# A change to a kernel

A Trainium2 kernel in raw Bass. Each change is traced through the code before it is run; then its result is given, and at the end why.

## The inputs

From the reference program:

~~~python
D_MODEL = 1024
BATCH = 1
SEQ = 1024
DEPTH = 1
DEC_BATCH = 1
DEC_SEQ = 1024
PAST_LEN = 128
MIX_W = D_MODEL
POOL_W = MIX_W // 2
N_POOL = 4
POOL_GROUP = POOL_W // N_POOL
POOL_WINDOWS = (2, 4, 8, 16)
HEAD_DIM = 64
N_HEADS = (MIX_W - POOL_W) // HEAD_DIM
N_KV = 2
GROUP = N_HEADS // N_KV
Q_W = N_HEADS * HEAD_DIM
KV_W = N_KV * HEAD_DIM
IN_W = POOL_W + Q_W + 2 * KV_W
AX_DIM = HEAD_DIM // 2
ROPE_THETA = 10000.0
GRID_W = 64
Q_BLOCK = 128
D_FF = ((8 * D_MODEL // 3 + 255) // 256) * 256
PLE_DIM = 256
EPS = 1e-6
kernel_name = "hybrid_pool_gqa_axial_encoder"
_drawn_inputs = setup_inputs
def setup_inputs(seed: int = 0) -> dict:
    key = jax.random.key(seed)
    ks = jax.random.split(key, 24)
    f32 = jnp.float32
    def nrm(k, shape, scale):
        return jax.random.normal(k, shape, f32) * scale
    def gain(k, shape):
        return 1.0 + 0.05 * jax.random.normal(k, shape, f32)
    return {
        "x_prompt": nrm(ks[0], (BATCH, SEQ, D_MODEL), 1.0),
        "x_sample": nrm(ks[1], (DEC_BATCH, DEC_SEQ, D_MODEL), 1.0),
        "p_prompt": nrm(ks[2], (DEPTH, BATCH, SEQ, PLE_DIM), 1.0),
        "p_sample": nrm(ks[3], (DEPTH, DEC_BATCH, DEC_SEQ, PLE_DIM), 1.0),
        "ln_mix_pre": gain(ks[4], (DEPTH, D_MODEL)),
        "ln_mix_post": gain(ks[5], (DEPTH, D_MODEL)),
        "w_in": nrm(ks[6], (DEPTH, D_MODEL, IN_W), D_MODEL ** -0.5),
        "pool_w": nrm(ks[7], (DEPTH, N_POOL, POOL_GROUP, POOL_GROUP), POOL_GROUP ** -0.5),
        "pool_scale": gain(ks[8], (DEPTH, POOL_W)),
        "q_norm": gain(ks[9], (DEPTH, HEAD_DIM)),
        "k_norm": gain(ks[10], (DEPTH, HEAD_DIM)),
        "w_out": nrm(ks[11], (DEPTH, MIX_W, D_MODEL), MIX_W ** -0.5),
        "ln_ffn_pre": gain(ks[12], (DEPTH, D_MODEL)),
        "ln_ffn_post": gain(ks[13], (DEPTH, D_MODEL)),
        "w_gate": nrm(ks[14], (DEPTH, D_MODEL, D_FF), D_MODEL ** -0.5),
        "w_up": nrm(ks[15], (DEPTH, D_MODEL, D_FF), D_MODEL ** -0.5),
        "w_down": nrm(ks[16], (DEPTH, D_FF, D_MODEL), D_FF ** -0.5),
        "w_ple_proj": nrm(ks[17], (DEPTH, PLE_DIM, D_MODEL), PLE_DIM ** -0.5),
        "w_ple_gate": nrm(ks[18], (DEPTH, D_MODEL, D_MODEL), D_MODEL ** -0.5),
        "b_ple_gate": nrm(ks[19], (DEPTH, D_MODEL), 0.02),
    }
def setup_inputs(seed=0):
    import zlib
    import numpy as np
    out = dict(_drawn_inputs(seed))
    spreads = {}
    factors = {'q_norm': 8.0, 'k_norm': 8.0, 'b_ple_gate': 29.053}
    for name, (base, spread) in spreads.items():
        noise = np.random.default_rng([zlib.crc32(name.encode()), seed]).standard_normal(out[name].shape)
        drawn = base * np.exp(spread * noise) if base else spread * noise
        out[name] = __import__('jax').numpy.asarray(drawn.astype(out[name].dtype))
    for name, factor in factors.items():
        out[name] = (out[name] * factor).astype(out[name].dtype)
    return out
~~~

## The kernel

This version passes the check below. Parts that the changes do not touch are left out, as marked.

~~~python
import itertools
from collections import namedtuple
from contextlib import ExitStack
import numpy as np
import concourse.bass as bass
from concourse import mybir
F32 = mybir.dt.float32
F32R = mybir.dt.float32r
BF16 = mybir.dt.bfloat16
ALU = mybir.AluOpType
ACT = mybir.ActivationFunctionType
AX = mybir.AxisListType
P = 128
D = 1024
SEQ = 1024
NSEQ = 2
KT = D // P
NT = SEQ // P
# ... lines 19 to 34 left out
CH = 512
NCH = NSEQ * SEQ // CH
NP = 7
# ... lines 38 to 42 left out
NJ = DFF // P // 2
# ... lines 44 to 56 left out
UNITS = ffn_units()
NU = len(UNITS)
NST = NU * NP
LASTP = len(DPART) - 1
FIRST_OF = {u.fill: u.n for u in reversed(UNITS)}
NG = NJ
# ... lines 63 to 67 left out
EV_OUT = tuple(evict_counts(k) for k in range(3))
# ... lines 69 to 77 left out
FILL_USE = {}
USES = []
for _f in (0, 5):
    FILL_USE[_f] = len(USES)
    USES += [("piece", 0)] * (NP * len(fill_pieces(_f)))
    if _f == 5:
        POST_SQ = len(USES)
        USES += [("piece", 0)] * KT
# ... lines 86 to 92 stand in the diff
def hi_landed(slot, uses):
    return 16 * len(range(slot, uses, 3))
class Signal:
    def __init__(self, sem, start=0):
        self.sem, self.base, self.count = sem, start, 0
    def by(self, ins, n=1):
        ins.then_inc(self.sem, n)
# ... lines 100 to 105 left out
    last = NSEQ * NH - 1
# ... lines 107 to 125 left out
def encoder_layer(nc, x, p, ident_d, cos_d, sin_d, edge_d, g_mix_pre, g_mix_post, w_in, pool_w,
# ... lines 127 to 135 left out
    x2_d = nc.dram_tensor("x2_turned", (NSEQ, P, KT, SEQ), F32, kind="Internal").ap()
    top = ExitStack()
    with top:
        def sem(name):
            return top.enter_context(nc.semaphore(name))
        def sb(stack, name, shape, dt=F32):
            return stack.enter_context(nc.sbuf_tensor(name, shape, dt))
        ps = top.enter_context(nc.psum_tensor("ps", [P, 8, 512], F32))
        pair = lambda b: ps[:, b:b + 2, :].rearrange("p b n -> p (b n)")
# ... lines 145 to 239 left out
        reg = sb(s_reg, "reg", [P, KG, NP, 2, CH], F32R)
        sb(s_reg, "reg_rest", [P, 2 * CH])
        s_reg.close()
        s_acc = ExitStack()
        sb(s_acc, "reg_front", [P, 3 * NP * 2 * CH])
# ... lines 245 to 264 stand in the diff
        fhi = sb(two, "fhi", [P, 3, 2, CH], F32R)
        ws = sb(two, "ws", [P, 2, 2, CH])
        ring = sb(two, "ring", [P, 3, 2, 2, CH], F32R)
        ev = sb(two, "ev", [P, 3, 2, CH])
        g11 = sb(two, "g11", [P, CH])
        stg = sb(two, "stg", [P, 3, 2 * CH])
        sumsq = sb(two, "sumsq", [P, SEQ])
# ... lines 272 to 274 left out
        rnorm = sb(two, "rnorm", [P, SEQ])
        two.close()
        S = {n: sem(n) for n in (
# ... lines 278 to 289 left out
            "t_done", "g11_out", "ev_out0", "ev_out1", "ev_out2", "f_hi", "f_lo", "raw_w2", "f_sq",
            "sum_split", "sum_done", "sum_root", "x2_scaled", "x2_sum", "x2_out", "ple_in0", "ple_in1",
            "xr_in0", "xr_in1", "p_in", "pp_turned", "pp_hi", "pp_split", "g_hi", "g_split", "gate_done",
            "proj_done", "sig_done", "prod_done", "y_ready", "y_turned", "y_out", "y_st0", "y_st1",
            "x2_hi", "x2_split", "x2_free", "fb_in", "xb_in0", "xb_in1", "sq_done0", "fx_done",
# ... lines 295 to 300 stand in the diff
                 **{f"pl_out{b}": (f"xa_in{b}", 16 * NT) for b in range(2)}}
        def on(name):
            return S[later[name][0]]
        def at_least(name, n):
            return on(name), later[name][1] + n
# ... lines 306 to 318 left out
                    raw_block(u, 0, 1), sum_block(u, 1), raw_block(u, 1, 1))[i]
        def half_landed(u, m):
            h = 2 * u.n + m
# ... lines 322 to 327 stand in the diff
            if k < 6:
                return wraw[:, k // 2, k % 2 * D:(k % 2 + 1) * D]
            return ws[:, k - 6].rearrange("p x n -> p (x n)")
        def ctraw(n):
            return stg[:, n % 2]
        block = top.enter_context(nc.Block())
        @block.sync
        def _(sp):
            def const(dst, src):
                sp.dma_start(dst, src).then_inc(consts_in, 16)
# ... lines 338 to 453 left out
            def stage_in(use, src):
                if use >= 3:
                    kind, n = USES[use - 3]
                    if kind == "piece":
                        sp.wait_ge(S["stg_free"], PIECES[use - 2])
                    else:
                        sp.wait_ge(S["x2_out"], 16 * (n + 1))
                dst = stg[:, use % 3, 0:src.shape[1] * src.shape[2]]
                sp.dma_start(dst.rearrange("p (k n) -> p k n", n=src.shape[2]), src)\
                    .then_inc(S[f"stg_in{use % 3}"], 16)
# ... lines 464 to 474 left out
            def forms_landed(f):
# ... lines 476 to 480 left out
                for k in range(3):
                    sp.wait_ge(*at_least(f"fhi_out{k}", hi_landed(k, HI_USES * (NG * s + pairs))))
            def ff_rows(u, at, forms, e):
                return fff_d[u.seq, :, at:at + forms, u.j, e, :]
            def hi_out(u, r):
# ... lines 486 to 489 left out
                else:
                    sp.wait_ge(S["f_lo"], 4 * n + 4)
                at, forms, e = ((0, 1, 0), (3, 2, 0), (1, 2, 0), (5, 2, 0), (5, 2, 1))[r]
                src = fhi[:, slot] if forms == 2 else fhi[:, slot, 0:1]
                sp.dma_start(ff_rows(u, at, forms, e), src.bitcast(F32)).then_inc(on(f"fhi_out{slot}"), 16)
            def lo_out(u, r):
                n = NG * u.seq + u.j
                sp.wait_ge(S["f_lo"], 4 * n + r + 1)
                if r == 0:
# ... lines 499 to 504 stand in the diff
                             ev[:, tile]).then_inc(S[f"ev_out{tile}"], 16)
            def norm_in(u, i):
                if 1 <= u.j <= 3 and i in (0, 2, 4) and 3 * (u.j - 1) + i // 2 < KT:
                    n = 3 * (u.j - 1) + i // 2
                    if n == 0:
                        for k in range(3):
                            sp.wait_ge(S[f"ev_out{k}"], 16 * EV_OUT[k][FIRST_OF[5]])
                    stage_in(POST_SQ + n, f_d[0, :, n, :].rearrange("p (t n) -> p t n", t=2))
                if 6 <= u.j <= 9:
# ... lines 514 to 517 left out
                    if i in (2, 5):
                        sp.wait_ge(S["x2_sum"], n + 1)
                        sp.dma_start(x2_d[0, :, n, :], stg[:, (POST_X2 + 2 * n) % 3, :]).then_inc(S["x2_out"], 16)
# ... lines 521 to 557 left out
            for u in UNITS:
                for i in range(NP):
# ... lines 560 to 577 left out
                    if u.down and u.part == LASTP and i == 6:
                        f_out(u, 2, "a_end", 0, 0)
                    if i == 1 and u.n + 1 < NU:
                        weights_in(UNITS[u.n + 1], 1)
                    if i == 5 and u.n + 2 < NU:
# ... lines 583 to 588 stand in the diff
                            if m == 0 and f % 5:
                                forms_landed(f)
                            fill_in(f, m)
# ... lines 592 to 622 stand in the diff
                s, n = divmod(m, KT)
# ... lines 624 to 653 stand in the diff
        @block.gpsimd
        def _(pool):
            step = Signal(S["step_g"])
            def go(ins):
                step.by(ins)
                pool.wait_ge(step.sem, step.value)
                alone(pool)
            nc.gpsimd.memset(chan[:], 0.0).then_inc(S["pads_set"], 1)
            stage_end(pool)
            def windows(job):
# ... lines 664 to 667 left out
                if job >= NH:
                    pool.wait_ge(*at_least("chan_in", 16 * (grp + 1)))
# ... lines 670 to 728 left out
            def sums(u, which):
                n = u.n
                s0, s1 = sum_block(u, 0), sum_block(u, 1)
                if which == 0:
# ... lines 733 to 735 left out
                    ins = nc.gpsimd.tensor_tensor(s0, raw_block(u, 0, 0), raw_block(u, 1, 0), ALU.subtract)
                elif which == 1:
# ... lines 738 to 741 left out
                    ins = nc.gpsimd.tensor_tensor(s1, raw_block(u, 1, 1), s0, ALU.subtract)
                elif which == 2:
                    ins = nc.gpsimd.tensor_tensor(raw_block(u, 1, 0), raw_block(u, 1, 0), raw_block(u, 1, 1),
                                                  ALU.add)
                else:
                    pool.wait_ge(S["w_split"], NP * n + 2)
                    ins = nc.gpsimd.tensor_tensor(s1, raw_block(u, 0, 1), s1, ALU.subtract)
                ins.then_inc(S["w_sums"], 1)
            def forms_of(u, which):
                n = NG * u.seq + u.j
                if which == 0:
                    pool.wait_ge(S["ff_done"], 4 * n + 3)
                    ins = nc.gpsimd.tensor_tensor(ev[:, 1, 1], ev[:, 1, 0], ev[:, 2, 0], ALU.subtract)
                elif which == 1:
                    pool.wait_ge(S["t_done"], 4 * n + 1)
                    ins = nc.gpsimd.tensor_tensor(ev[:, 2, 0], ev[:, 2, 0], g11[:], ALU.subtract)
                elif which == 2:
                    pool.wait_ge(S["t_done"], 4 * n + 2)
                    ins = nc.gpsimd.tensor_tensor(ev[:, 2, 1], ev[:, 1, 0], ev[:, 2, 0], ALU.subtract)
                else:
                    pool.wait_ge(S["ff_done"], 4 * n + 4)
                    pool.wait_ge(S["t_done"], 4 * n + 3)
                    ins = nc.gpsimd.tensor_tensor(ev[:, 0, 1], ev[:, 0, 0], ev[:, 2, 1], ALU.subtract)
# ... lines 765 to 812 left out
                nc.gpsimd.tensor_tensor(fb[:, n], fb[:, n], xb[:, n % 2], ALU.add).then_inc(S["fx_done"], 1)
        @block.tensor
        def _(pe):
            def mm(out, lhs, rhs, start, stop):
                return nc.tensor.matmul(out, lhs, rhs, start=start, stop=stop)
            def turn(out, src):
                return nc.tensor.transpose(out, src, ident[:])
# ... lines 820 to 977 left out
            def turn_back(n, which):
# ... lines 979 to 984 left out
                src = (x1, h2)[which]
# ... lines 986 to 1018 left out
            def token_sums(t, src, bank):
                for e in range(2):
                    last = mm(ps[:, bank, :], ones[:], src[:, e, :], e == 0, e == 1)
                last.then_inc(S["sum_done"], 1)
# ... lines 1023 to 1029 left out
            for u in UNITS:
                for i in range(NP):
                    if not u.down and u.seq == 1 and u.j == 4 and i in (3, 6):
                        pe.wait_ge(S["b_sum"], u.n + 1)
                        pe.wait_ge(S["sum_split"], 1 + (i == 6))
                        token_sums(i == 6, sumhl, 2 + (i == 6))
                    if not u.down and u.seq == 1 and u.j == 5 and i == 1:
                        pe.wait_ge(S["sum_root"], 1)
                    if u.n or i >= 2:
                        product(u, i)
# ... lines 1040 to 1085 stand in the diff
                        for r, (a, e) in enumerate(((0, 0), (0, 1), (1, 0))):
                            last = mm(ps[:, 4 + t, :], psp[:, m % 2, a, k * P:(k + 1) * P],
# ... lines 1088 to 1102 stand in the diff
            copy = lambda out, src, **k: nc.scalar.activation(out, src, ACT.Copy, **k)
            def root(out, sums, n):
                return nc.scalar.activation(out, sums, ACT.Sqrt, bias=eps[:, 0:1], scale=1.0 / n)
            act.wait_ge(S["first_in"], 32)
# ... lines 1107 to 1110 left out
            def square(n):
# ... lines 1112 to 1116 left out
                root(small[:, s:s + 1], small[:, s:s + 1], D).then_inc(S["x_root"], 1)
# ... lines 1118 to 1267 left out
            def fill_hi(f, i):
# ... lines 1269 to 1278 left out
                for n, (k, size) in enumerate(fill_pieces(f)):
                    use = FILL_USE[f] + i * len(fill_pieces(f)) + n
# ... lines 1281 to 1285 left out
            def silu(u, which):
                n = NG * u.seq + u.j
                if which == 0:
# ... lines 1289 to 1292 left out
                    out, src = g11[:], ps[:, 0, :]
# ... lines 1294 to 1297 left out
            def ff_hi(u, r):
                n = NG * u.seq + u.j
                use = HI_USES * n + r
                slot = use % 3
                act.wait_ge(*at_least(f"fhi_out{slot}", hi_landed(slot, use)))
                if use >= 3 and (use - 3) % HI_USES < 4:
                    act.wait_ge(S["f_lo"], 4 * ((use - 3) // HI_USES) + (use - 3) % HI_USES + 1)
                if r == 0:
                    act.wait_ge(S["ff_done"], 4 * n + 1)
                    copy(fhi[:, slot, 0], g11[:]).then_inc(S["f_hi"], 1)
# ... lines 1308 to 1311 left out
            def middle(u):
                act.wait_ge(S["step_done"], NP * u.n + 1)
                act.wait_ge(S["d_end"], u.n)
                act.wait_ge(S["ev_out0"], 16 * EV_OUT[0][u.n])
# ... lines 1316 to 1321 stand in the diff
                    act.wait_ge(S[f"stg_in{use % 3}"], 16 * (use // 3 + 1))
                    nc.scalar.activation(stg[:, use % 3, :], stg[:, use % 3, :], ACT.Square).then_inc(S["f_sq"], 1)
                if u.j == 5 and i == 0:
                    act.wait_ge(S["sum_done"], 2)
                    root(rnorm[:], pair(2), D).then_inc(S["sum_root"], 1)
# ... lines 1327 to 1346 left out
            for st in range(-2, NST + 1):
                u, i = UNITS[min(max(st, 0) // NP, NU - 1)], st % NP
                inside = 0 <= st < NST
# ... lines 1350 to 1367 left out
                if inside and u.down and u.part == 0 and i == 5:
                    act.wait_ge(S["step_done"], NP * u.n + 5)
                    copy(acc[:, acc_at(u, 1)].rearrange("p x n -> p (x n)"), pair(0)).then_inc(S["a_end"], 1)
                if inside and not u.down and u.seq == 1:
                    norm_step(u, i)
                for f in (0, 5):
# ... lines 1374 to 1434 stand in the diff
            step = Signal(S["step_v"])
            V = nc.vector
            def go(ins):
                step.by(ins)
                dve.wait_ge(step.sem, step.value)
# ... lines 1440 to 1589 left out
            def fill_lo(fill, i):
                pieces = fill_pieces(fill)
                for n, (k, size) in enumerate(pieces):
                    use = FILL_USE[fill] + i * len(pieces) + n
# ... lines 1594 to 1597 left out
                    dve.sem_inc(S["stg_free"], 1)
# ... lines 1599 to 1603 left out
                V.tensor_tensor(flat(ev[:, 0]), flat(ev[:, 0]), pair(2), ALU.add).then_inc(S["b_sum"], 1)
# ... lines 1605 to 1632 left out
                V.tensor_tensor(flat(out), flat(t), pair(0), ALU.add).then_inc(S["a_end"], 1)
# ... lines 1634 to 1646 left out
                V.tensor_tensor(flat(out), flat(base), pair(4), ALU.add).then_inc(S["c_end"], 1)
# ... lines 1648 to 1660 left out
                V.tensor_tensor(flat(out), flat(base), pair(6), ALU.add).then_inc(S["d_end"], 1)
# ... lines 1662 to 1667 left out
                    dve.sem_inc(S["a_end"], 1)
# ... lines 1669 to 1671 left out
            def ff_lo(u, r):
# ... lines 1673 to 1675 left out
                if r == 0:
                    dve.wait_ge(S["t_done"], 4 * n + 2)
                    V.tensor_tensor(g11[:].bitcast(F32R), g11[:], f(fhi[:, slot, 0]), ALU.subtract)\
                        .then_inc(S["f_lo"], 1)
                    return
                src = flat(ev[:, (1, 2, 0)[r - 1]])
                dve.wait_ge(S["t_done"], 4 * n + (3, 4, 4)[r - 1])
                out = src.bitcast(F32R)
                if r == 3:
                    use = HI_USES * n + 4
                    dve.wait_ge(*at_least(f"fhi_out{use % 3}", hi_landed(use % 3, use)))
                    dve.wait_ge(S["f_lo"], 4 * n + 2)
                    out = flat(fhi[:, use % 3])
                V.tensor_tensor(out, src, f(flat(fhi[:, slot])), ALU.subtract).then_inc(S["f_lo"], 1)
            def sum_halves(t, out):
# ... lines 1691 to 1696 stand in the diff
                    if n < KT:
                        use = POST_SQ + n
                        dve.wait_ge(S["f_sq"], n + 1)
                        if n == 0:
                            go(V.tensor_copy(sumsq[:], stg[:, use % 3, :]))
                        else:
                            go(V.tensor_tensor(sumsq[:], sumsq[:], stg[:, use % 3, :], ALU.add))
                        dve.sem_inc(S["stg_free"], 1)
                if u.j == 4 and i in (1, 4):
                    if i == 4:
                        dve.wait_ge(S["sum_done"], 1)
                    sum_halves(i == 4, sumhl)
                if u.j == 5 and 1 <= i <= 4:
                    dve.wait_ge(S["sum_root"], 1)
                    r = rnorm[:, (i - 1) * 256:i * 256]
                    go(V.reciprocal(r, r))
                if 6 <= u.j <= 9 and i in (1, 4):
                    n = 2 * (u.j - 6) + (i == 4)
                    use = POST_X2 + 2 * n
# ... lines 1716 to 1733 left out
            for st in range(-2, NST + 1):
                u, i = UNITS[min(max(st, 0) // NP, NU - 1)], st % NP
                inside = 0 <= st < NST
# ... lines 1737 to 1761 left out
                if inside and not u.down and i == 6:
                    gated(u, 2)
                if inside and not u.down and u.seq == 1:
                    norm_step(u, i)
                for fill in (0, 5):
# ... lines 1767 to 1782 stand in the diff
                dve.wait_ge(S["sig_done"], m + 1)
                dve.wait_ge(S["proj_done"], m + 1)
                V.tensor_tensor(t, t, pair(4), ALU.mult).then_inc(S["prod_done"], 1)
                dve.wait_ge(S["prod_done"], m + 1)
                if s == 0:
                    dve.wait_ge(S[f"xr_in{n % 2}"], 16 * (n // 2 + 1))
# ... lines 1789 to 1836 stand in the diff
    row, col = (t // GRID_W).astype(np.float32), (t % GRID_W).astype(np.float32)
    ax = HD // 2
    inv = (1.0 / (np.float32(ROPE_THETA) ** (np.arange(0, ax, 2, dtype=np.float32) / np.float32(ax))))
# ... lines 1840 to 1874 left out
~~~

## The check

Each version is built for the chip and then run in the instruction-level simulator with its race detector on. The run must end, and the outputs must be finite and agree with the reference within bounds. A version can fail by a data race, a semaphore race, a deadlock, NaN or inf, wrong values, a read of memory that it has not written, or a refusal by the build. The simulator fills memory that was never written with NaN and refuses most reads of bytes that still belong to an earlier tile.

## Change 1, to the kernel above

~~~diff
--- before.py
+++ after.py
@@ -86,7 +86,7 @@
         POST_X2 = len(USES)
         USES += [("row", n) for n in range(KT) for _ in range(2)]
 PLE_USE = len(USES)
-USES += [("piece", 0)] * KT
+USES += [("piece", 0)] * (2 + KT)
 PIECES = tuple(itertools.accumulate([0] + [kind == "piece" for kind, _ in USES]))
 FILL_PIECE = {0: 0, 5: NP * len(fill_pieces(0))}
 HI_USES = 5
@@ -245,20 +245,31 @@
         acc = sb(s_acc, "acc", [P, 8, 2, CH])
         s_acc.close()
         s_ple = ExitStack()
-        x2r = sb(s_ple, "x2r", [P, KT, 2, SEQ], F32R)
+        x2h = sb(s_ple, "x2h", [P, KT - 3, SEQ], F32R)
+        xr = sb(s_ple, "xr", [P, 2, SEQ])
+        x2l = sb(s_ple, "x2l", [P, KT - 3, SEQ], F32R)
+        x2e = sb(s_ple, "x2e", [P, 2, SEQ], F32R)
+        x2f = sb(s_ple, "x2f", [P, 3, 2, SEQ], F32R)
+        sumsq2 = sb(s_ple, "sumsq2", [P, SEQ])
+        fb = sb(s_ple, "fb", [P, KT, SEQ])
+        x2o_0 = sb(s_ple, "x2o_0", [P, 2, SEQ], F32R)
         graw = sb(s_ple, "graw", [P, 2, KT * P])
-        praw = sb(s_ple, "praw", [P, 2, 2 * P])
-        gsp = sb(s_ple, "gsp", [P, 2, 2, KT * P], F32R)
-        psp = sb(s_ple, "psp", [P, 2, 2, 2 * P], F32R)
+        x2o_1 = sb(s_ple, "x2o_1", [P, 2, SEQ], F32R)
+        s_xw = ExitStack()
+        xw = sb(s_xw, "xw", [P, 3, SEQ])
+        s_xw.close()
+        s_hl = ExitStack()
+        plehl = sb(s_hl, "plehl", [P, 2, 2, CH], F32R)
+        s_hl.close()
+        xb = sb(s_ple, "xb", [P, 2, SEQ])
+        sqb = sb(s_ple, "sqb", [P, SEQ])
         ptok = sb(s_ple, "ptok", [P, NT, PLE])
         pturn = sb(s_ple, "pturn", [P, 2, 2, SEQ], F32R)
         sig = sb(s_ple, "sig", [P, 2, SEQ])
         yrow = sb(s_ple, "yrow", [P, 2, NT, P])
-        xr = sb(s_ple, "xr", [P, 2, SEQ])
-        fb = sb(s_ple, "fb", [P, KT, SEQ])
-        xb = sb(s_ple, "xb", [P, 2, SEQ])
-        sqb = sb(s_ple, "sqb", [P, SEQ])
-        plehl = sb(s_ple, "plehl", [P, 2, 2, CH], F32R)
+        psp = sb(s_ple, "psp", [P, 2, 2, 2 * P], F32R)
+        praw = sb(s_ple, "praw", [P, 2, 2 * P])
+        gsp = sb(s_ple, "gsp", [P, 2, 2, KT * P], F32R)
         s_ple.close()
         sb(two, "reg_all", [P, KG * NP * 2 * CH + 2 * CH])
         wraw = sb(two, "wraw", [P, 3, 4 * CH])
@@ -295,6 +306,8 @@
             "pads_set", "u_st0", "u_st1", "q_st0", "q_st1")}
         later = {**{f"op_in{i}": (f"strip_in{i}", 32) for i in range(NP)}, "fhi_out0": ("strip_in7", 32),
                  "fhi_out1": ("x1_stored", 16 * NSEQ * NT), "fhi_out2": ("xa_in0", 32 * NT),
+                 **{f"pr_in{b}": (f"q_st{b}", 24 * NT) for b in range(2)},
+                 "ps_hi": ("c_hi", NSEQ * NT), "ps_split": ("c_split", NSEQ * NT),
                  "chan_in": ("pw_raw", 16), "q_back": ("first_in", 32),
                  **{f"ct_in{b}": (f"u_st{b}", 8 * NT) for b in range(2)},
                  **{f"at_out{b}": (f"q_st{b}", 8 * NT) for b in range(2)},
@@ -322,6 +335,12 @@
             return S[f"raw_w{h % 3}"], sum(16 * (2 if UNITS[v // 2].down else 4) for v in range(h % 3, h + 1, 3))
         def acc_at(u, block):
             return 4 * u.q + block
+        def x2_half(s, k, e):
+            if s and k >= 3:
+                return x2_half(0, k - 3, e)
+            if s:
+                return (x2o_0, x2o_1, x2e)[k][:, e]
+            return x2f[:, k, e] if k < 3 else (x2h, x2l)[e][:, k - 3]
         def strip_place(k):
             return strips[:, k]
         def out_place(k):
@@ -499,6 +518,44 @@
                     sp.dma_start(ff_rows(u, 0, 1, 1), g11[:].unsqueeze(1)).then_inc(S["g11_out"], 16)
                 else:
                     sp.dma_start(ff_rows(u, (0, 3, 1)[r], 2, 1), ev[:, r]).then_inc(S[f"ev_out{r}"], 16)
+            def ahead_in(n, src):
+                use = PLE_USE + n
+                if n < 3:
+                    sp.wait_ge(*at_least(f"fhi_out{n}", hi_landed(n, HI_USES * NG * NSEQ)))
+                    sp.wait_ge(S["f_lo"], 4 * NG * NSEQ)
+                else:
+                    sp.wait_ge(S["stg_free"], PIECES[use - 2])
+                dst = xw[:, use % 3].rearrange("p (k n) -> p k n", n=src.shape[2])
+                sp.dma_start(dst, src).then_inc(S[f"stg_in{use % 3}"], 16)
+            def gate_tile(m):
+                n = m % KT
+                return w_pgate[:, n * P:(n + 1) * P].rearrange("(k p) n -> p k n", p=P)
+            def x2_row_in(k):
+                if k == 0:
+                    sp.wait_ge(S["x2_out"], 16 * KT)
+                ahead_in(2 + k, x2_d[0, :, k, :].rearrange("p (t n) -> p t n", t=2))
+            def gate_in(m):
+                if m < 4:
+                    sp.wait_ge(S["w_split"], NP * (NU - 1))
+                else:
+                    sp.wait_ge(S["g_split"], m - 1)
+                sp.dma_start(graw[:, m % 2].rearrange("p (k n) -> p k n", n=P), gate_tile(m))\
+                    .then_inc(S[f"ple_in{m % 2}"], 16)
+            def proj_in(m):
+                n = m % KT
+                if m < 2:
+                    sp.wait_ge(S["g11_out"], 16 * NG * NSEQ)
+                else:
+                    sp.wait_ge(*at_least("ps_split", m - 1))
+                sp.dma_start(praw[:, m % 2].rearrange("p (k n) -> p k n", n=P),
+                             w_proj[:, n * P:(n + 1) * P].rearrange("(k p) n -> p k n", p=P))\
+                    .then_inc(on(f"pr_in{m % 2}"), 16)
+            def tokens_in(s):
+                if s:
+                    sp.wait_ge(S["pp_turned"], 1)
+                else:
+                    sp.wait_ge(S["w_split"], NST)
+                sp.dma_start(ptok[:], p[s * NT:(s + 1) * NT].rearrange("t p n -> p t n")).then_inc(S["p_in"], 16)
             def f_out(u, tile, done, row, half):
                 sp.wait_ge(S[done], u.n + 1)
                 sp.dma_start(f_d[u.seq, :, row + 2 * u.q:row + 2 * u.q + 2, half * CH:(half + 1) * CH],
@@ -583,6 +640,20 @@
                         weights_in(UNITS[u.n + 2], 0)
                     if not u.down and u.seq == 1:
                         norm_in(u, i)
+                    if u.n == NU - 6 and i in (2, 4):
+                        ahead_in(i // 2 - 1, gate_tile(i // 2 - 1))
+                    if u.n == NU - 3 and i >= 4:
+                        x2_row_in(i - 4)
+                    if u.n == NU - 2 and i in (3, 4, 5):
+                        x2_row_in(i)
+                    if u.n == NU - 1 and i in (2, 3):
+                        gate_in(i)
+                    if u.n == NU - 1 and i in (3, 4):
+                        x2_row_in(i + 3)
+                    if u.n == NU - 1 and i == 6:
+                        proj_in(0)
+                        proj_in(1)
+                        tokens_in(0)
                     for f, n in FIRST_OF.items():
                         m = NP * u.n + i + (6 if f % 5 else 5) - NP * n
                         if f and 0 <= m < NP:
@@ -592,31 +663,17 @@
             u = UNITS[-1]
             f_out(u, 0, "c_end", 0, 1)
             f_out(u, 2, "d_end", KG, 0)
-            for k in range(3):
-                sp.wait_ge(S[f"ev_out{k}"], 16 * EV_OUT[k][NU])
-            sp.wait_ge(S["step_done"], NST)
-            sp.wait_ge(S["stg_free"], PIECES[PLE_USE])
-            def tile_in(m):
-                n, b = m % KT, m % 2
-                if m >= 2:
-                    sp.wait_ge(S["g_split"], m - 1)
-                sp.dma_start(graw[:, b].rearrange("p (k n) -> p k n", n=P),
-                             w_pgate[:, n * P:(n + 1) * P].rearrange("(k p) n -> p k n", p=P))\
-                    .then_inc(S[f"ple_in{b}"], 16)
-                sp.dma_start(praw[:, b].rearrange("p (k n) -> p k n", n=P),
-                             w_proj[:, n * P:(n + 1) * P].rearrange("(k p) n -> p k n", p=P))\
-                    .then_inc(S[f"ple_in{b}"], 16)
             def residual_in(n):
                 if n >= 2:
                     sp.wait_ge(S["y_ready"], n - 1)
+                else:
+                    sp.wait_ge(S["step_done"], NST)
                 sp.dma_start(xr[:, n % 2], x2_d[0, :, n, :]).then_inc(S[f"xr_in{n % 2}"], 16)
-            def tokens_in(s):
-                if s:
-                    sp.wait_ge(S["pp_turned"], 1)
-                sp.dma_start(ptok[:], p[s * NT:(s + 1) * NT].rearrange("t p n -> p t n")).then_inc(S["p_in"], 16)
             def x1_in(n):
                 if n >= 2:
                     sp.wait_ge(S["fx_done"], n - 1)
+                else:
+                    sp.wait_ge(S["sum_done"], 4)
                 sp.dma_start(xb[:, n % 2].rearrange("p (c n) -> p c n", c=2),
                              x1t_d[2:4, :, n, :].rearrange("c p n -> p c n")).then_inc(S[f"xb_in{n % 2}"], 16)
             def y_store(m):
@@ -624,30 +681,29 @@
                 sp.wait_ge(S["y_out"], m + 1)
                 sp.dma_start(y[s * NT:(s + 1) * NT, :, n * P:(n + 1) * P].rearrange("t p n -> p t n"),
                              yrow[:, m % 2]).then_inc(S[f"y_st{m % 2}"], 16)
-            tile_in(0)
-            for k in range(KT):
-                stage_in(PLE_USE + k, x2_d[0, :, k, :].rearrange("p (t n) -> p t n", t=2))
-                if k == 2:
-                    tokens_in(0)
-                    tile_in(1)
             residual_in(0)
             residual_in(1)
+            for k in range(3):
+                sp.wait_ge(S[f"ev_out{k}"], 16 * EV_OUT[k][NU])
+            sp.wait_ge(S["d_end"], NU)
             sp.dma_start(fb[:], f_d[1]).then_inc(S["fb_in"], 16)
-            x1_in(0)
-            x1_in(1)
+            proj_in(2)
             for m in range(2 * KT):
+                if m + 4 < 2 * KT:
+                    gate_in(m + 4)
+                if m >= 2:
+                    y_store(m - 2)
+                if 2 <= m + 1 < KT:
+                    residual_in(m + 1)
+                if m + 3 < 2 * KT:
+                    proj_in(m + 3)
                 if m == 1:
                     tokens_in(1)
-                if m + 1 < 2 * KT and m:
-                    tile_in(m + 1)
-                if m:
-                    if 2 <= m + 1 < KT:
-                        residual_in(m + 1)
-                    y_store(m - 1)
-                if m in (5, 6):
-                    for n in range(4 * (m - 5) + 2, min(KT, 4 * (m - 5) + 6)):
+                if m in (4, 5, 6):
+                    for n in ((0, 1), (2, 3, 4, 5), (6, 7))[m - 4]:
                         x1_in(n)
-            y_store(2 * KT - 1)
+            for m in range(2 * KT - 2, 2 * KT):
+                y_store(m)
             for b in range(2):
                 sp.wait_ge(S[f"y_st{b}"], 16 * KT)
             alone(sp)
@@ -1040,46 +1096,39 @@
             def turn_tokens(s):
                 pe.wait_ge(S["p_in"], 16 * (s + 1))
                 if s:
-                    pe.wait_ge(S["sig_done"], KT)
                     pe.wait_ge(S["prod_done"], KT)
+                    pe.wait_ge(S["y_out"], KT - 1)
+                else:
+                    pe.wait_ge(S["c_end"], NU)
+                    pe.wait_ge(S["d_end"], NU)
                 for k in range(2):
                     for t in range(NT):
-                        last = turn(ps[:, 2 + 2 * k + t // 4, (t % 4) * P:(t % 4 + 1) * P],
+                        last = turn(ps[:, 4 + 2 * k + t // 4, (t % 4) * P:(t % 4 + 1) * P],
                                     ptok[:, t, k * P:(k + 1) * P])
                 last.then_inc(S["pp_turned"], 1)
             def turn_y(m):
                 pe.wait_ge(S["y_ready"], m + 1)
                 pe.wait_ge(S["y_out"], m)
+                if m == 0:
+                    pe.wait_ge(S["pp_split"], 1)
                 for t in range(NT):
                     last = turn(ps[:, 6 + t // 4, (t % 4) * P:(t % 4 + 1) * P], sig[:, m % 2, t * P:(t + 1) * P])
                 last.then_inc(S["y_turned"], 1)
-            def gate_tile(m):
-                s, n = divmod(m, KT)
-                pe.wait_ge(S["g_split"], m + 1)
-                if m >= 2:
-                    pe.wait_ge(S["sig_done"], m - 1)
-                if n == 1:
-                    pe.wait_ge(S["pp_split"], s + 1)
-                for k in range(KT):
-                    if n == 0:
-                        pe.wait_ge(S["x2_split"], m + k + 1)
-                    if m == 5 and k == 4:
-                        pe.wait_ge(S["sum_split"], 3)
-                        pe.wait_ge(S["prod_done"], m)
-                        for t in range(2):
-                            token_sums(t, plehl[:, t], 4 + t)
-                    for t in range(2):
-                        for r, (a, e) in enumerate(((0, 0), (0, 1), (1, 0))):
-                            last = mm(ps[:, 2 * (m % 2) + t, :], gsp[:, m % 2, a, k * P:(k + 1) * P],
-                                      x2r[:, k, e, t * CH:(t + 1) * CH], k == 0 and r == 0,
-                                      k == KT - 1 and r == 2)
-                    if m == KT - 1 and k < KT - 1:
-                        last.then_inc(S["x2_free"], 1)
-                last.then_inc(S["gate_done"], 1)
+            def gate_row(m, k):
+                for t in range(2):
+                    for r, (a, e) in enumerate(((0, 0), (0, 1), (1, 0))):
+                        last = mm(ps[:, 2 * (m % 2) + t, :], gsp[:, m % 2, a, k * P:(k + 1) * P],
+                                  x2_half(m // KT, k, e)[:, t * CH:(t + 1) * CH], k == 0 and r == 0,
+                                  k == KT - 1 and r == 2)
+                if k == KT - 1:
+                    last.then_inc(S["gate_done"], 1)
+                elif m == KT - 1 and k < KT - 3:
+                    last.then_inc(S["x2_free"], 1)
             def embed_tile(m):
                 pe.wait_ge(S["pp_split"], m // KT + 1)
+                pe.wait_ge(*at_least("ps_split", m + 1))
                 pe.wait_ge(S["prod_done"], m)
-                if m == 5:
+                if m == 3:
                     pe.wait_ge(S["sum_root"], 2)
                 for k in range(2):
                     for t in range(2):
@@ -1088,15 +1137,36 @@
                                       pturn[:, k, e, t * CH:(t + 1) * CH], k == 0 and r == 0,
                                       k == 1 and r == 2)
                 last.then_inc(S["proj_done"], 1)
-            for n, done in enumerate(("a_end", "b_sum", "c_end", "d_end")):
-                pe.wait_ge(S[done], NU)
-            for m in range(2 * KT):
-                gate_tile(m)
-                if m % KT == 0:
-                    turn_tokens(m // KT)
-                if m:
-                    turn_y(m - 1)
-                embed_tile(m)
+            pe.wait_ge(S["a_end"], NU)
+            pe.wait_ge(S["b_sum"], NU)
+            pe.wait_ge(S["g_split"], 2)
+            for k in range(KT):
+                pe.wait_ge(S["x2_split"], k + 1)
+                for m in range(2):
+                    gate_row(m, k)
+                if k == 3:
+                    turn_tokens(0)
+            embed_tile(0)
+            for m in range(2, 2 * KT):
+                pe.wait_ge(S["g_split"], m + 1)
+                pe.wait_ge(S["sig_done"], m - 1)
+                for k in range(KT):
+                    if m == KT:
+                        pe.wait_ge(S["x2_split"], KT + k + 1)
+                    gate_row(m, k)
+                    if m == 4 and k == 3:
+                        pe.wait_ge(S["sum_split"], 3)
+                        pe.wait_ge(S["prod_done"], 3)
+                        for t in range(2):
+                            token_sums(t, plehl[:, t], 4 + t)
+                    if m == KT + 1 and k == 3:
+                        turn_tokens(1)
+                    if m == 2 * KT - 1 and k in (3, 6):
+                        embed_tile(m - 1 + k // 6)
+                turn_y(m - 2)
+                if m < 2 * KT - 1:
+                    embed_tile(m - 1)
+            turn_y(2 * KT - 2)
             turn_y(2 * KT - 1)
         @block.scalar
         def _(act):
@@ -1316,6 +1386,22 @@
                 act.wait_ge(S["f_lo"], 4 * (NG * (u.seq + 1) if u.down else NG * u.seq + u.j))
                 act.wait_ge(S["acc_sum"], POOL_ADDS[u.n])
                 copy(ev[:, 0].rearrange("p x n -> p (x n)"), pair(0)).then_inc(S["a_mid"], 1)
+            def tile_hi(m):
+                if m < 2:
+                    use = PLE_USE + m
+                    act.wait_ge(S["x2_out"], 16 * KT)
+                    act.wait_ge(S[f"stg_in{use % 3}"], 16 * (use // 3 + 1))
+                    src = xw[:, use % 3]
+                else:
+                    act.wait_ge(S["gate_done"], m - 1)
+                    act.wait_ge(S[f"ple_in{m % 2}"], 16 * (m // 2))
+                    src = graw[:, m % 2]
+                copy(gsp[:, m % 2, 0], src).then_inc(S["g_hi"], 1)
+            def row_hi(k):
+                use = PLE_USE + 2 + k
+                act.wait_ge(S["step_done"], NP * (NU - 2) if k < 3 else NP * (NU - 1) + k - 2)
+                act.wait_ge(S[f"stg_in{use % 3}"], 16 * (use // 3 + 1))
+                copy(x2_half(0, k, 0), xw[:, use % 3]).then_inc(S["x2_hi"], 1)
             def norm_step(u, i):
                 if 1 <= u.j <= 3 and i in (1, 3, 5) and 3 * (u.j - 1) + i // 2 < KT:
                     use = POST_SQ + 3 * (u.j - 1) + i // 2
@@ -1374,61 +1460,71 @@
                     m = st + 4 - NP * FIRST_OF[f]
                     if 0 <= m < NP:
                         fill_hi(f, m)
-            def tile_hi(m):
-                b = m % 2
-                act.wait_ge(S[f"ple_in{b}"], 32 * (m // 2 + 1))
+                if inside and u.n == NU - 6 and i in (4, 6):
+                    tile_hi(i // 2 - 2)
+                if inside and u.n == NU - 2 and i in (1, 3, 5):
+                    row_hi(i // 2)
+                if inside and u.n == NU - 1 and i >= 2:
+                    row_hi(i + 1)
+            def proj_hi(m):
+                if m == 0:
+                    act.wait_ge(S["ev_out2"], 16 * EV_OUT[2][NU])
                 if m >= 2:
                     act.wait_ge(S["proj_done"], m - 1)
-                copy(gsp[:, b, 0], graw[:, b])
-                copy(psp[:, b, 0], praw[:, b]).then_inc(S["g_hi"], 1)
+                act.wait_ge(*at_least(f"pr_in{m % 2}", 16 * (m // 2 + 1)))
+                copy(psp[:, m % 2, 0], praw[:, m % 2]).then_inc(on("ps_hi"), 1)
             def tokens_hi(s):
                 act.wait_ge(S["pp_turned"], s + 1)
-                if s:
-                    act.wait_ge(S["proj_done"], KT)
                 for k in range(2):
-                    last = copy(pturn[:, k, 0], pair(2 + 2 * k))
+                    last = copy(pturn[:, k, 0], pair(4 + 2 * k))
                 last.then_inc(S["pp_hi"], 1)
+            def second_hi(k):
+                if k >= 3:
+                    act.wait_ge(S["x2_free"], k - 2)
+                act.wait_ge(S["fx_done"], k + 1)
+                copy(x2_half(1, k, 0), fb[:, k]).then_inc(S["x2_hi"], 1)
             def y_rows(m):
                 b = m % 2
                 act.wait_ge(S["y_turned"], m + 1)
                 if m >= 2:
                     act.wait_ge(S[f"y_st{b}"], 16 * (m // 2))
+                else:
+                    act.wait_ge(S[f"ev_out{b}"], 16 * EV_OUT[b][NU])
                 copy(yrow[:, b].rearrange("p t n -> p (t n)"), pair(6)).then_inc(S["y_out"], 1)
-            tile_hi(0)
-            for k in range(KT):
-                use = PLE_USE + k
-                act.wait_ge(S[f"stg_in{use % 3}"], 16 * (use // 3 + 1))
-                copy(x2r[:, k, 0], stg[:, use % 3, :]).then_inc(S["x2_hi"], 1)
+            proj_hi(0)
+            tokens_hi(0)
             for m in range(2 * KT):
                 s, n = divmod(m, KT)
-                if m + 1 < 2 * KT:
-                    tile_hi(m + 1)
+                if m == 4:
+                    act.wait_ge(S["sum_done"], 4)
+                    root(rnorm[:], pair(4), D).then_inc(S["sum_root"], 1)
                 if m == KT - 1:
-                    for k in range(KT):
-                        if k < KT - 1:
-                            act.wait_ge(S["x2_free"], k + 1)
-                        else:
-                            act.wait_ge(S["gate_done"], KT)
-                        act.wait_ge(S["fx_done"], k + 1)
-                        copy(x2r[:, k, 0], fb[:, k]).then_inc(S["x2_hi"], 1)
+                    for k in range(3, KT):
+                        second_hi(k)
+                if m == KT + 1:
+                    tokens_hi(1)
                 act.wait_ge(S["gate_done"], m + 1)
                 if m >= 2:
                     act.wait_ge(S["y_turned"], m - 1)
                 nc.scalar.activation(sig[:, m % 2], pair(2 * (m % 2)), ACT.Sigmoid,
                                      bias=bgate[:, n:n + 1]).then_inc(S["sig_done"], 1)
-                if n == 0:
-                    tokens_hi(s)
-                if m:
-                    y_rows(m - 1)
-                if m in (2, 3):
+                if m + 2 < 2 * KT:
+                    tile_hi(m + 2)
+                if m >= 2:
+                    y_rows(m - 2)
+                if m + 1 < 2 * KT:
+                    proj_hi(m + 1)
+                if m in (1, 2):
                     act.wait_ge(S["fb_in"], 16)
-                    for k in range(4 * m - 8, 4 * m - 4):
+                    act.wait_ge(S["x2_split"], KT)
+                    for k in range(4 * m - 4, 4 * m):
                         if k:
                             act.wait_ge(S["sq_done0"], k)
                         nc.scalar.activation(sqb[:], fb[:, k], ACT.Square).then_inc(S["f_sq"], 1)
-                if m == 4:
-                    act.wait_ge(S["sum_done"], 4)
-                    root(rnorm[:], pair(4), D).then_inc(S["sum_root"], 1)
+                if m == KT - 2:
+                    for k in range(3):
+                        second_hi(k)
+            y_rows(2 * KT - 2)
             y_rows(2 * KT - 1)
         @block.vector
         def _(dve):
@@ -1691,6 +1787,20 @@
                 go(V.tensor_copy(out[:, 0], sumsq[:, t * CH:(t + 1) * CH]))
                 V.tensor_tensor(out[:, 1], sumsq[:, t * CH:(t + 1) * CH], f(out[:, 0]), ALU.subtract)\
                     .then_inc(S["sum_split"], 1)
+            def tile_lo(m):
+                dve.wait_ge(S["g_hi"], m + 1)
+                src = xw[:, (PLE_USE + m) % 3] if m < 2 else graw[:, m % 2]
+                V.tensor_tensor(gsp[:, m % 2, 1], src, f(gsp[:, m % 2, 0]), ALU.subtract).then_inc(S["g_split"], 1)
+                if m < 2:
+                    dve.wait_ge(S["g_split"], m + 1)
+                    dve.sem_inc(S["stg_free"], 1)
+            def row_lo(k):
+                use = PLE_USE + 2 + k
+                dve.wait_ge(S["x2_hi"], k + 1)
+                V.tensor_tensor(x2_half(0, k, 1), xw[:, use % 3], f(x2_half(0, k, 0)), ALU.subtract)\
+                    .then_inc(S["x2_split"], 1)
+                dve.wait_ge(S["x2_split"], k + 1)
+                dve.sem_inc(S["stg_free"], 1)
             def norm_step(u, i):
                 if 1 <= u.j <= 4 and (u.j, i) != (1, 0) and i in (0, 2, 4):
                     n = 3 * (u.j - 1) + i // 2 - 1
@@ -1767,16 +1877,25 @@
                     m = st + 4 - NP * FIRST_OF[fill]
                     if 0 <= m < NP:
                         fill_lo(fill, m)
-            def tile_lo(m):
-                b = m % 2
-                dve.wait_ge(S["g_hi"], m + 1)
-                V.tensor_tensor(gsp[:, b, 1], graw[:, b], f(gsp[:, b, 0]), ALU.subtract)
-                V.tensor_tensor(psp[:, b, 1], praw[:, b], f(psp[:, b, 0]), ALU.subtract).then_inc(S["g_split"], 1)
+                if inside and u.n == NU - 6 and i in (4, 6):
+                    tile_lo(i // 2 - 2)
+                if inside and u.n == NU - 2 and i in (1, 3, 5):
+                    row_lo(i // 2)
+                if inside and u.n == NU - 1 and i >= 2:
+                    row_lo(i + 1)
+            def proj_lo(m):
+                dve.wait_ge(*at_least("ps_hi", m + 1))
+                V.tensor_tensor(psp[:, m % 2, 1], praw[:, m % 2], f(psp[:, m % 2, 0]), ALU.subtract)\
+                    .then_inc(on("ps_split"), 1)
             def tokens_lo(s):
                 dve.wait_ge(S["pp_hi"], s + 1)
                 for k in range(2):
-                    last = V.tensor_tensor(pturn[:, k, 1], pair(2 + 2 * k), f(pturn[:, k, 0]), ALU.subtract)
+                    last = V.tensor_tensor(pturn[:, k, 1], pair(4 + 2 * k), f(pturn[:, k, 0]), ALU.subtract)
                 last.then_inc(S["pp_split"], 1)
+            def second_lo(k):
+                dve.wait_ge(S["x2_hi"], KT + k + 1)
+                V.tensor_tensor(x2_half(1, k, 1), fb[:, k], f(x2_half(1, k, 0)), ALU.subtract)\
+                    .then_inc(S["x2_split"], 1)
             def y_sum(m):
                 s, n = divmod(m, KT)
                 t = sig[:, m % 2]
@@ -1789,48 +1908,45 @@
                 else:
                     dve.wait_ge(S["fx_done"], n + 1)
                 V.tensor_tensor(t, t, xr[:, n % 2] if s == 0 else fb[:, n], ALU.add).then_inc(S["y_ready"], 1)
-            tile_lo(0)
-            for k in range(KT):
-                use = PLE_USE + k
-                dve.wait_ge(S["x2_hi"], k + 1)
-                V.tensor_tensor(x2r[:, k, 1], stg[:, use % 3, :], f(x2r[:, k, 0]), ALU.subtract)\
-                    .then_inc(S["x2_split"], 1)
-                dve.wait_ge(S["x2_split"], k + 1)
-                dve.sem_inc(S["stg_free"], 1)
+            proj_lo(0)
+            tokens_lo(0)
             for m in range(2 * KT):
-                s, n = divmod(m, KT)
+                if m == KT - 1:
+                    for k in range(3, KT):
+                        second_lo(k)
+                if m == KT + 1:
+                    tokens_lo(1)
+                if m + 2 < 2 * KT:
+                    tile_lo(m + 2)
                 if m:
                     y_sum(m - 1)
                 if m + 1 < 2 * KT:
-                    tile_lo(m + 1)
-                if m == KT - 1:
-                    for k in range(KT):
-                        dve.wait_ge(S["x2_hi"], KT + k + 1)
-                        V.tensor_tensor(x2r[:, k, 1], fb[:, k], f(x2r[:, k, 0]), ALU.subtract)\
-                            .then_inc(S["x2_split"], 1)
-                if n == 0:
-                    tokens_lo(s)
-                if m in (2, 3):
-                    for k in range(4 * m - 8, 4 * m - 4):
+                    proj_lo(m + 1)
+                if m in (1, 2):
+                    for k in range(4 * m - 4, 4 * m):
                         dve.wait_ge(S["f_sq"], KT + k + 1)
                         if k == 0:
-                            ins = V.tensor_copy(sumsq[:], sqb[:])
+                            ins = V.tensor_copy(sumsq2[:], sqb[:])
                         else:
                             dve.wait_ge(S["sq_done0"], k)
-                            ins = V.tensor_tensor(sumsq[:], sumsq[:], sqb[:], ALU.add)
+                            ins = V.tensor_tensor(sumsq2[:], sumsq2[:], sqb[:], ALU.add)
                         ins.then_inc(S["sq_done0"], 1)
+                if m == 2:
+                    halves = sumsq2[:].rearrange("p (t n) -> p t n", t=2)
+                    dve.wait_ge(S["sq_done0"], KT)
+                    go(V.tensor_copy(plehl[:, :, 0], halves))
+                    V.tensor_tensor(plehl[:, :, 1], halves, f(plehl[:, :, 0]), ALU.subtract)\
+                        .then_inc(S["sum_split"], 1)
                 if m == 4:
-                    dve.wait_ge(S["sq_done0"], KT)
-                    go(V.tensor_copy(plehl[:, :, 0], sumsq[:].rearrange("p (t n) -> p t n", t=2)))
-                    V.tensor_tensor(plehl[:, :, 1], sumsq[:].rearrange("p (t n) -> p t n", t=2),
-                                    f(plehl[:, :, 0]), ALU.subtract).then_inc(S["sum_split"], 1)
-                if m == 5:
                     dve.wait_ge(S["sum_root"], 2)
                     go(V.reciprocal(rnorm[:], rnorm[:]))
-                if m in (5, 6):
-                    for k in range(4 * (m - 5), 4 * (m - 5) + 4):
+                if m in (4, 5):
+                    for k in range(4 * (m - 4), 4 * (m - 4) + 4):
                         V.scalar_tensor_tensor(out=fb[:, k], in0=fb[:, k], scalar=gpost2[:, k:k + 1], in1=rnorm[:],
                                                op0=ALU.mult, op1=ALU.mult).then_inc(S["x2_scaled"], 1)
+                if m == KT - 2:
+                    for k in range(3):
+                        second_lo(k)
             y_sum(2 * KT - 1)
 def rope_tables():
     t = np.arange(SEQ)
~~~

### Trace

**Step 1. Hunks in order.**
- USES: two more pieces, so gate tiles 0 and 1 and eight x2 rows pass through `xw`.
- SBUF: `x2r` becomes `x2h`, `x2l`, `x2f`, `x2e`, `x2o_0`, `x2o_1`; `xw` shares bytes with `plehl`, `xb`, `sqb`; `gsp` and the rest move.
- `later`: `pr_in0/1` on `q_st0/1`, `ps_hi` on `c_hi`, `ps_split` on `c_split`.
- `x2_half`: the index map for the x2 halves.
- sync: early loads inside the last units, then a reordered tail loop.
- tensor: tokens turn into banks 4–7 instead of 2–5; gates 0 and 1 interleave; `turn_y` lags by two.
- scalar and vector: `tile_*`, `row_*`, `proj_*`, `second_*`, and a new tail order.

**Step 2. Where do the new tensors lie?** In words per partition, with KG = 4 (`acc` ends where `reg_rest` does): reg area 0–29696, `wraw` to 35840, `fhi` to 38912, `ws` to 40960, `ring` to 47104, `ev` to 50176, `g11` to 50688, `stg` to 53760, `sumsq` to 54784.
The new list gives `x2h` 0, `xr` 5120, `x2l` 7168, `x2e` 12288, `x2f` 14336, `sumsq2` 20480, `fb` 21504 (exactly `acc`), `x2o_0` 29696, `graw` 31744, `x2o_1` 33792, `xw` 35840 (exactly `fhi`), `ptok` 38912, `pturn` 40960, `sig` 45056, `yrow` 47104, `psp` 49152, `praw` 50176, `gsp` 50688–54784.
Every piece falls on a boundary of an old buffer.

**Step 3. Are the early rows written over live bytes?** `x2h[k-3]` is reg block 0, step k-3, and `x2l[k-3]` is block 1, step k-3. `row_hi(3)` waits `step_done` NP*(NU-1)+1, so step 0 of the last unit is done; `row_hi(7)` waits +5, so step 4 is done. Rows 0–2 go to block 2 after unit NU-3. That needs a last part of two blocks, and the DPART lines are left out.
`gsp` lies on `stg` and `sumsq`; `tile_hi(0)` waits `x2_out` 16*KT, after the last row left `stg`. `graw` on the middle third of `wraw` waits `w_split` NP*(NU-1); which third the last unit uses depends on NU, which is not printed.

**Step 4. `xw` slots.** `ahead_in(n)` for n < 3 waits `fhi_out{n}` but writes slot `(PLE_USE+n) % 3`. These agree only if PLE_USE is a multiple of 3. It equals 7*(a+b)+24, a and b being the lengths of the unseen `fill_pieces`. This stays open. From n = 3 on, `stg_free` ≥ PIECES[use-2] covers use-3, and `tile_lo` and `row_lo` raise it after their own split is complete.
`sqb` is on slot 2: ACT waits `x2_split` KT. `plehl` is written by DVE after its own reads. `xb` over `plehl` waits `sum_done` 4, after PE read it.

**Step 5. Shared semaphores.** The counts on `c_hi`, `c_split` and `q_st` before the bases NSEQ*NT and 24*NT are in left-out lines. Within the tail, `pr_in0` reaches 16 for m=0 and 32 for m=2; `proj_in(2)` waits `ps_split` 1, after `proj_lo(0)` read the slot.

**Step 6. First trips of the tail.** PE runs gates 0 and 1 in banks 0–3 after `a_end` and `b_sum`. After k=3, `turn_tokens(0)` uses banks 4–7, after `c_end` and `d_end`. `embed_tile(0)` waits `pp_split` 1, so ACT and DVE have finished with banks 4–7.
At m=2: `g_split` 3, `sig_done` 1, gate 2, `turn_y(0)`, `embed_tile(1)`. `turn_y(0)` needs `y_ready` 1, from `embed_tile(0)` and DVE's m=1 trip. ACT's squares at m=1 follow `proj_hi(2)`, so DVE reaches its own squares. No cycle here.

**Step 7. Middle trips.** At m=4, k=3, `token_sums` writes banks 4 and 5 after `prod_done` 3, with embeds 0–2 issued. ACT's `root` gives `sum_root` 2, and `embed_tile(3)` waits for it. SP at m=4..6 loads `x1_in(0..7)`; `x1_in(7)` needs `fx_done` 6, from rows scaled by DVE at m=4 and 5.
At m=7, `x2_free` is raised for k=0..4, and `second_hi(3..7)` waits 1..5: destination row k-3 against read row k-3. This matches, and gate 8 waits `x2_split` KT+k+1.

**Step 8. Second token turn.** PE at m=9, after k=3, runs `turn_tokens(1)`. It waits `prod_done` 8 (banks 4, 5 free) and `y_out` 7 (banks 6, 7 free of y tile 6). It writes banks 4–7; k=1 goes to `2 + 2k`-style banks now at 6 and 7.
The readers are `tokens_hi(1)` on ACT and `tokens_lo(1)` on DVE, both at m=9, reading `pair(4 + 2 * k)`; the second read is banks 6 and 7. They end in `pp_split` 2.
What does PE do next? Gate rows k=4..7 of m=9, with no wait (the `x2_split` wait is only for m == KT). Then `turn_y(7)` writes `ps[:, 6 + t // 4, ...]`, the same banks 6 and 7.

**Step 9. Is `turn_y(7)` held until `pp_split` 2?** Its waits are `y_ready` 8, `y_out` 7 and, only `if m == 0`, `pp_split` 1.
`y_ready` 8 comes from `y_sum(7)`, on DVE's m=8 trip, before `tokens_lo(1)` on m=9. `y_out` 7 comes from `y_rows(6)`, on ACT's m=8 trip, before `tokens_hi(1)`. PE already held both: `y_out` 7 was waited in `turn_tokens(1)`, and `y_ready` 8 does not depend on the tokens.
The first wait on `pp_split` 2 is in `embed_tile(8)`, issued after `turn_y(7)`. The waits at m=9's head, `g_split` 10 and `sig_done` 8, are earlier too.
So a PE write to banks 6 and 7 has no order against an ACT read and a DVE read of them. At m=0 the guard was not even needed, since `embed_tile(0)` had waited. The 24 gate matmuls between give time, not order. The Trainium skill's PSUM page says that two engines on one bank and quadrant must be kept apart by semaphore, with no arbitration in hardware.

**Step 10. The end of the tail.** At m=15, `embed_tile(14)` and `(15)` run after k=3 and k=6; the latter needs `prod_done` 15 from `y_sum(14)`, reachable after `sig_done` 15 and `proj_done` 15. `turn_y(13)`, `(14)`, `(15)` follow, and ACT and SP drain the last two tiles. No hang.

**Step 11. Weighing.** The tail's waits form no cycle and the printed overlays fit. The fault that holds on the printed lines is `turn_y(7)` against the second token reads in banks 6 and 7. Wrong values would need the write to arrive first, which the gap may prevent; a detector working from order should report the race. The open slot question in step 4 would be the same kind of failure.

Verdict before the run: it fails with a data race (chance of passing: 12 in 100).

### Result

The version failed with a data race.

~~~text
PsumBankConflict: PSUM bank conflict (core 0): PE WRITE(ps) and the earlier Activation READ(ps) both use PSUM bank 6, partitions 0-31, and nothing orders them: the earlier instruction is Activation instruction #1372 and engine PE is only synchronized with Activation instructions through #1369.
Prior Instruction I-20333 : ACT Activation out=[dt.float32r@pturn_set+2048:[[4096, 128], [1, 1024]]] in=[dt.float32@ps_set+3072:[[4096, 128], [1, 1024]], 0, 1, 0] func=ActivationFunctionType.Copy  update:S[pp_hi]++1
Current Instruction I-16049 :  PE Matmult wait:S[y_out]>=7 out=[dt.float32@ps_set+3072:[[4096, 128], [1, 128]]] in=[dt.float32@ident_set:[[128, 128], [1, 128]], dt.float32@sig_set+1024:[[2048, 128], [1, 128]]] start_tensor_calc=True stop_tensor_calc=True is_transpose=True tile_size=(128, 128) tile_position=(0, 0) 
~~~

## Trying a fix

Step 9 found this: `y_out` >= 7 and `sig_set+1024` mark `turn_y(7)`, and ACT #1372 is `tokens_hi(1)`'s k=1 copy of bank 6 (`ps_set+3072`), past the synchronized #1369. PE needs `pp_split` 2 before that transpose, which also covers DVE's read.

~~~diff
--- before.py
+++ after.py
@@ -1110,6 +1110,6 @@
                 pe.wait_ge(S["y_ready"], m + 1)
                 pe.wait_ge(S["y_out"], m)
-                if m == 0:
-                    pe.wait_ge(S["pp_split"], 1)
+                if m == KT - 1:
+                    pe.wait_ge(S["pp_split"], 2)
                 for t in range(NT):
                     last = turn(ps[:, 6 + t // 4, (t % 4) * P:(t % 4 + 1) * P], sig[:, m % 2, t * P:(t + 1) * P])
~~~

`pp_split` 2 follows both token reads, so banks 6 and 7 are free. `turn_y(0)` stays ordered by `embed_tile(0)`'s wait. No cycle is added: `turn_tokens(1)` is issued earlier, and neither `tokens_hi(1)` nor `tokens_lo(1)` needs `y_turned` 8. What remains is a second fault in tiles 8 to 15 that the first one hid. Their printed bank and slot waits agree, so passing is likely. Chance of passing: 87 in 100.

The patched version passed the check.

The run confirms that the reported conflict is gone and that no second fault follows in tiles 8 to 15; the patched version was not run on a chip. The patch cures the fault. It gives up only the chance for `turn_y(7)` to run before the token split ends, for which `embed_tile(8)` waits next anyway. Dropping the m == 0 wait loses no order, as the forecast says.

## Why change 1 failed

PE may rewrite a PSUM bank, in the same quadrants, only after waits that cover the last reader on every other engine, directly or through other waits; gate matmuls in between are no such wait. Before change 1 the tokens turned into banks 2 to 5, apart from the y tiles' 6 and 7.

The Trainium skill's PSUM page has PE and ACT collide on one bank and quadrant without arbitration, so a chip is exposed if the accesses overlap, and a read that comes after the write takes y values for token values; the matmuls may hide it. Change 1 was not run on a chip.

The trace in hindsight. The verdict before the run was right. Steps 8 and 9 decided it. The count of 24 holds (four rows of six).

Step 2 is false in "Every piece falls on a boundary of an old buffer": `xr` starts at 5120, inside `reg`. Step 8's "`2 + 2k`-style banks" is loose wording, since the code is now `4 + 2 * k`, but its banks are right. Step 9 is false in "PE already held both": PE had waited `y_out` 7 and `prod_done` 8, but no wait before `turn_y(7)` covers `y_ready` 8. The conclusion stands, since `y_ready` 8 does not depend on the token copies.

Steps 3, 4 and 5 rested on left-out lines (DPART, `fill_pieces`, the earlier counts) and said so. The open doubt of step 4, the `xw` slot, stands unchanged in the patched version, so the check did not object to it there.

To carry over. When a change moves a result into PSUM banks that a later writer also uses, check on each trip of that writer that the waits made by then order the write after the last readers on every other engine, directly or through other semaphores, on the second sequence's trip as well as the first; a guard for m == 0 says nothing of m == KT - 1.
